# Four-layer transformer: differential, shared-KV, stick-breaking and forgetting attention with feed-forward blocks

A Trainium2 kernel in Tile, and a series of changes to it. Each change is traced through the code, then its result is given.

The kernel keeps the residual stream of 256 tokens by 1024 features in the SBUF tile `x` and runs four attention layers, each followed by a squared-ReLU or a convolutional gated feed-forward part. Weights are loaded from the sync queue into `raw` tiles and split into float32r parts `whi` and `wlo`, and `mm3` adds three partial products into PSUM. Projections and output accumulators share the PSUM tag `acc`, attention scores use `sc` and transposes use `tp`, and ScalarE and VectorE move the results back to SBUF. `Down` keeps four accumulators, two per token tile, open over all column groups of a feed-forward part and hands them to `finish` in its last `go`. Semaphores between engines come from the recorded tile dependencies, and when all slots of its tag are held, a new tile waits until an earlier tile of its tag has had its last use.

## The inputs

The reference program's inputs, by name, type and shape:

~~~text
x: float32 [1, 256, 1024]
mem: float32 [1, 256, 1024]
a_norm_attn: float32 [1, 1024]
a_w_in: float32 [1, 1024, 2560]
a_lambda: float32 [1, 4, 64]
a_subln: float32 [1, 128]
a_mem_norm: float32 [1, 1024]
a_w_mem_kv: float32 [1, 1024, 512]
a_w_out: float32 [1, 1024, 1024]
a_norm_mlp: float32 [1, 1024]
a_w_up: float32 [1, 1024, 4096]
a_w_down: float32 [1, 4096, 1024]
kv_norm: float32 [1024]
w_kv: float32 [1024, 1536]
b_norm_attn: float32 [1, 1024]
b_w_in: float32 [1, 1024, 1024]
b_mem_norm: float32 [1, 1024]
b_w_mem_kv: float32 [1, 1024, 512]
b_w_out: float32 [1, 1024, 1024]
b_norm_mlp: float32 [1, 1024]
b_w_up: float32 [1, 1024, 4096]
b_w_down: float32 [1, 4096, 1024]
final_norm: float32 [1024]
sb_pre_g_2: float32 [1, 1024]
sb_w_qkv_2: float32 [1, 1024, 3072]
sb_w_o_2: float32 [1, 1024, 1024]
sb_post_g_2: float32 [1, 1024]
kv_norm_g_2: float32 [1024]
w_kvf_2: float32 [1024, 2064]
b_f_2: float32 [16]
fox_pre_g_2: float32 [1, 1024]
fox_w_q_2: float32 [1, 1024, 1024]
fox_w_o_2: float32 [1, 1024, 1024]
fox_post_g_2: float32 [1, 1024]
ffn_pre_g_2: float32 [2, 1024]
w_up_2: float32 [2, 1024, 5632]
conv_w_2: float32 [2, 3, 5632]
conv_b_2: float32 [2, 5632]
w_down_2: float32 [2, 2816, 1024]
ffn_post_g_2: float32 [2, 1024]
~~~

## The kernel

This version passes the check below.

~~~python
import math
from contextlib import ExitStack
import numpy as np
import concourse.bass as bass
import concourse.tile as tile
from concourse import mybir
F32 = mybir.dt.float32
F32R = mybir.dt.float32r
AF = mybir.ActivationFunctionType
ALU = mybir.AluOpType
PSUM = bass.MemoryType.PSUM
S, D, P = 256, 1024, 128
NT = S // P
KC = D // P
SELF_W = 768
F1 = 4 * D
F2 = ((8 * D // 3 + 127) // 128) * 128
H2 = 16
NEG = -1e30
EPS = 1e-6
LAM_INIT = 0.8 - 0.6 * math.exp(-0.3 * 0)
CLAMP = 80.0
C_ID = 0
C_COS = C_ID + P
C_SIN = C_COS + 128
C_MASK = C_SIN + 128
C_STRICT = C_MASK + 256
C_TRI = C_STRICT + 256
C_ONE = C_TRI + P
C_N = C_ONE + 256
def const_table():
    c = np.zeros((P, C_N), np.float32)
    i = np.arange(P)
    c[:, C_ID:C_ID + P] = np.eye(P)
    half = 32
    inv = (1.0 / (np.float32(10000.0) ** (np.arange(half, dtype=np.float32) / half))).astype(np.float32)
    ang = np.arange(S, dtype=np.float32)[:, None] * inv[None, :]
    cos, sin = np.cos(ang).astype(np.float32), np.sin(ang).astype(np.float32)
    for t in range(NT):
        cc, ss = cos[t * P:(t + 1) * P], sin[t * P:(t + 1) * P]
        ct, st = np.concatenate([cc, cc], 1), np.concatenate([-ss, ss], 1)
        o = t * 64
        c[:, C_COS + o:C_COS + o + 64] = ct
        c[:, C_SIN + o:C_SIN + o + 64] = st
    c[:, C_MASK + P:C_MASK + 2 * P] = np.where(i[None, :] <= i[:, None], 0.0, NEG)
    c[:, C_STRICT + P:C_STRICT + 2 * P] = np.where(i[None, :] < i[:, None], 0.0, NEG)
    c[:, C_TRI:C_TRI + P] = np.where(i[:, None] <= i[None, :], 1.0, 0.0)
    c[:, C_ONE:C_ONE + 256] = 1.0
    return c
def body(ctx, tc, d, out):
    nc = tc.nc
    mm = nc.tensor.matmul
    act = nc.scalar.activation
    V = nc.vector
    cst = ctx.enter_context(tc.tile_pool(name="cst", bufs=1))
    wp = ctx.enter_context(tc.tile_pool(name="wp", bufs=1))
    ap_ = ctx.enter_context(tc.tile_pool(name="act", bufs=1))
    sm = ctx.enter_context(tc.tile_pool(name="sm", bufs=4))
    pp = ctx.enter_context(tc.tile_pool(name="pp", bufs=1, space=PSUM))
    W_BUFS, RAW_BUFS, T_BUFS = 10, 3, 8
    nc.scalar.preload_act_table_set("natural_log_exp_and_others")
    def t512(name):
        return ap_.tile([P, 512], F32, name=name, tag="t512", bufs=T_BUFS)
    def acc_tile():
        return pp.tile([P, 512], F32, name="acc", tag="acc", bufs=4)
    def tp_tile():
        return pp.tile([P, 4, P], F32, name="tp", tag="tp", bufs=2)
    def sc_tile():
        return pp.tile([P, 512], F32, name="sc", tag="sc", bufs=2)
    def bc_row(ap1d, n):
        return bass.AP(tensor=ap1d.tensor, offset=ap1d.offset, ap=[[0, P], [1, n]])
    def gbc(ap1d):
        g = ap_.tile([P, D], F32, name="gb", tag="gb", bufs=1)
        nc.gpsimd.dma_start(g, bc_row(ap1d, D))
        return g
    mem = ap_.tile([P, NT, D], F32, name="mem", tag="vt", bufs=1)
    x = cst.tile([P, NT, D], F32, name="x")
    con = cst.tile([P, C_N], F32, name="con")
    gr1 = t512("gr1")
    nc.scalar.dma_start(con[:, :P], d["con"][:, :P])
    for t in range(NT):
        nc.scalar.dma_start(mem[:, t], d["mem"][0, t * P:(t + 1) * P, :])
    early = ["a_mem_norm", "b_mem_norm", "a_norm_attn"]
    late = ["a_norm_mlp", "kv_norm", "b_norm_attn", "b_norm_mlp", "sb_pre_g_2", "kv_norm_g_2", "fox_pre_g_2",
            ("ffn_pre_g_2", 0), ("ffn_pre_g_2", 1)]
    def vec(n):
        if isinstance(n, tuple):
            return d[n[0]][n[1]]
        a = d[n]
        return a if len(a.shape) == 1 else a[0]
    for i, n in enumerate(early):
        nc.gpsimd.dma_start(gr1[i * KC:(i + 1) * KC, :P], vec(n).rearrange("(c p) -> c p", p=P))
    for t in range(NT):
        nc.gpsimd.dma_start(x[:, t], d["x"][0, t * P:(t + 1) * P, :])
    nc.gpsimd.dma_start(con[:, P:], d["con"][:, P:])
    ident = con[:, C_ID:C_ID + P]
    mhalf = cst.tile([P, 8], F32, name="mhalf")
    V.memset(mhalf, -0.5)
    gain = {}
    def to_columns(rows, n, dst):
        tp = tp_tile()
        nc.tensor.transpose(tp[:, 0, :n], rows[:n, :P], ident[:n, :n])
        V.tensor_copy(dst, tp[:, 0, :n])
    def gain_columns(rows, names, tag):
        g = cst.tile([P, len(names) * KC], F32, name=tag)
        to_columns(rows, len(names) * KC, g)
        for i, n in enumerate(names):
            gain[n] = g[:, i * KC:(i + 1) * KC]
    def load(kcs, segs):
        n = sum(s[2] for s in segs)
        r = wp.tile([P, 2048], F32, name="raw", tag="raw", bufs=RAW_BUFS)
        rv = r[:, :len(kcs) * n].rearrange("p (k n) -> p k n", n=n)
        o = 0
        for w, c0, m, _ in segs:
            wv = w.rearrange("(k p) n -> p k n", p=P)
            nc.sync.dma_start(rv[:, :, o:o + m], wv[:, kcs[0]:kcs[-1] + 1, c0:c0 + m])
            o += m
        return rv
    def split(rv, kcs, segs):
        K, n = rv.shape[1], rv.shape[2]
        per = max(1, 1024 // n)
        res = []
        for k0 in range(0, K, per):
            k1 = min(K, k0 + per)
            hi = wp.tile([P, 1024], F32R, name="whi", tag="whi", bufs=W_BUFS)
            lo = wp.tile([P, 1024], F32R, name="wlo", tag="wlo", bufs=W_BUFS)
            hv = hi[:, :(k1 - k0) * n].rearrange("p (k n) -> p k n", n=n)
            lv = lo[:, :(k1 - k0) * n].rearrange("p (k n) -> p k n", n=n)
            if segs[0][3] is None:
                act(hv, rv[:, k0:k1], AF.Copy)
                V.tensor_tensor(lv, rv[:, k0:k1], hv.bitcast(F32), op=ALU.subtract)
            else:
                for k in range(k0, k1):
                    o = 0
                    for i, (_, _, m, g) in enumerate(segs):
                        if i + 1 < len(segs) and segs[i + 1][3] is g:
                            continue
                        e = sum(s[2] for s in segs[:i + 1])
                        gk = g[:, kcs[k]:kcs[k] + 1]
                        act(hv[:, k - k0, o:e], rv[:, k, o:e], AF.Copy, scale=gk)
                        V.scalar_tensor_tensor(lv[:, k - k0, o:e], rv[:, k, o:e], gk,
                                               hv[:, k - k0, o:e].bitcast(F32), op0=ALU.mult, op1=ALU.subtract)
                        o = e
            for k in range(k0, k1):
                res.append((hv[:, k - k0], lv[:, k - k0]))
        return res
    def weights(segs):
        res = []
        for k0 in range(0, KC, 4):
            kcs = list(range(k0, k0 + 4))
            res += split(load(kcs, segs), kcs, segs)
        return res
    def rows(w, k):
        segs = [(w, 0, D, None)]
        return split(load([k, k + 1], segs), [k, k + 1], segs)
    def mm3(acc, a, b, start, stop):
        mm(acc, lhsT=a[0], rhs=b[0], start=start, stop=False)
        mm(acc, lhsT=a[0], rhs=b[1], start=False, stop=False)
        mm(acc, lhsT=a[1], rhs=b[0], start=False, stop=stop)
    def rstd_of(parts, n, width):
        ss = parts[0]
        for p in parts[1:]:
            s2 = sm.tile([P, n], F32, name="ss2")
            V.tensor_tensor(s2, ss, p, op=ALU.add)
            ss = s2
        ms = sm.tile([P, n], F32, name="ms")
        V.tensor_scalar(ms, ss, 1.0 / width, EPS, op0=ALU.mult, op1=ALU.add)
        r = sm.tile([P, n], F32, name="rstd", bufs=6)
        nc.gpsimd.tensor_tensor(r, ms, mhalf[:, :n], op=ALU.pow)
        return r
    def sumsq(src):
        ss = sm.tile([P, 1], F32, name="ss")
        junk = t512("junk")
        act(junk[:, :src.shape[1]], src, AF.Square, accum_out=ss)
        return ss
    def row_rstd(xt):
        return rstd_of([sumsq(xt[:, 0:512]), sumsq(xt[:, 512:1024])], 1, D)
    def yT_tiles():
        return (ap_.tile([P, KC, S], F32R, name="yTh", tag="yTh", bufs=2),
                ap_.tile([P, KC, S], F32R, name="yTl", tag="yTl", bufs=2))
    def to_T(dst, t, y, c0, g=None):
        n = y.shape[1] // P
        tp = tp_tile()
        for i in range(n):
            nc.tensor.transpose(tp[:, i, :], y[:, i * P:(i + 1) * P], ident)
        ts = slice(t * P, (t + 1) * P)
        if g is None:
            h, l = dst[0][:, c0:c0 + n, ts], dst[1][:, c0:c0 + n, ts]
            act(h, tp[:, :n], AF.Copy)
            V.tensor_tensor(l, tp[:, :n], h.bitcast(F32), op=ALU.subtract)
        else:
            for i in range(n):
                h, l = dst[0][:, c0 + i, ts], dst[1][:, c0 + i, ts]
                gk = g[:, c0 + i:c0 + i + 1]
                act(h, tp[:, i], AF.Copy, scale=gk)
                V.scalar_tensor_tensor(l, tp[:, i], gk, h.bitcast(F32), op0=ALU.mult, op1=ALU.subtract)
    def row_T(dst, t, xt, g=None, scale=None):
        for c in range(2):
            y = xt[:, c * 512:(c + 1) * 512]
            if scale is not None:
                ys = t512("y")
                V.tensor_scalar(ys, y, scale, None, op0=ALU.mult)
                y = ys
            to_T(dst, t, y, 4 * c, g)
    def tslice(yT, k, t):
        return (yT[0][:, k, t * P:(t + 1) * P], yT[1][:, k, t * P:(t + 1) * P])
    def proj(yT, segs, evac):
        ws = weights(segs)
        n = sum(s[2] for s in segs)
        for t in range(NT):
            acc = acc_tile()[:, :n]
            for k in range(KC):
                mm3(acc, tslice(yT, k, t), ws[k], k == 0, k == KC - 1)
            evac(t, acc)
    def eighth(r):
        r8 = sm.tile([P, 1], F32, name="r8")
        V.tensor_scalar(r8, r, 0.125, None, op0=ALU.mult)
        return r8
    def rope(acc, t, r, dst):
        n = acc.shape[1]
        h = n // 64
        a = acc.rearrange("p (h s e) -> p h s e", s=2, e=32)
        cb, sb = C_COS + t * 64, C_SIN + t * 64
        cos = con[:, cb:cb + 64][:, None, :].to_broadcast([P, h, 64])
        t1, t2 = t512("rp1")[:, :n], t512("rp2")[:, :n]
        t2v = t2.rearrange("p (h s e) -> p h s e", s=2, e=32)
        V.scalar_tensor_tensor(t1.rearrange("p (h e) -> p h e", e=64), acc.rearrange("p (h e) -> p h e", e=64), r,
                               cos, op0=ALU.mult, op1=ALU.mult)
        for s in range(2):
            sn = con[:, sb + 32 * s:sb + 32 * s + 32][:, None, :].to_broadcast([P, h, 32])
            V.scalar_tensor_tensor(t2v[:, :, s], a[:, :, 1 - s], r, sn, op0=ALU.mult, op1=ALU.mult)
        V.tensor_tensor(dst, t1, t2, op=ALU.add)
    def heads_T(z, dst, t, p0):
        n = z.shape[1] // P
        tp = tp_tile()
        for i in range(n):
            nc.tensor.transpose(tp[:, i, :], z[:, i * P:(i + 1) * P], ident)
        act(dst[p0 // 4][:, p0 % 4:p0 % 4 + n, t * P:(t + 1) * P], tp[:, :n], AF.Copy)
    def scores(qs, ks, t, nk):
        s = sc_tile()
        sv = s[:, :2 * nk].rearrange("p (c k) -> p c k", c=2)
        for c in range(2):
            mm(sv[:, c], lhsT=qs[c][:, t * P:(t + 1) * P], rhs=ks[c][:, :nk], start=True, stop=True)
        return sv
    def pairs(tile_, nk):
        return tile_[:, :2 * nk].rearrange("p (c k) -> p c k", c=2)
    def softmax_p(sv, causal, nk):
        p = pairs(t512("p"), nk)
        sums = sm.tile([P, 2], F32, name="sums")
        nm = sm.tile([P, 2], F32, name="nm")
        if causal:
            m = con[:, C_MASK + 256 - nk:C_MASK + 256]
            src = pairs(t512("e"), nk)
            for c in range(2):
                V.tensor_tensor_reduce(out=src[:, c], in0=sv[:, c], in1=m, scale=1.0, scalar=-3.0e38,
                                       op0=ALU.add, op1=ALU.max, accum_out=nm[:, c:c + 1])
        else:
            V.tensor_reduce(out=nm, in_=sv, op=ALU.max, axis=mybir.AxisListType.X)
            src = sv
        nn = sm.tile([P, 2], F32, name="nn")
        V.tensor_scalar(nn, nm, -1.0, None, op0=ALU.mult)
        for c in range(2):
            act(p[:, c], src[:, c], AF.Exp, bias=nn[:, c:c + 1], accum_out=sums[:, c:c + 1])
        r = sm.tile([P, 2], F32, name="rs")
        V.reciprocal(r, sums)
        return p, r
    def blocks_T(blocks):
        n = len(blocks)
        tp = tp_tile()
        for i, b in enumerate(blocks):
            nc.tensor.transpose(tp[:, i, :], b, ident)
        pT = t512("pT")[:, :n * P].rearrange("p (n k) -> p n k", k=P)
        act(pT, tp[:, :n], AF.Copy)
        return pT
    def times_v(p, nk, vs):
        nb = nk // P
        pT = blocks_T([p[:, c, b * P:(b + 1) * P] for c in range(2) for b in range(nb)])
        o = tp_tile()
        for c in range(2):
            for b in range(nb):
                mm(o[:, 0, c * 64:(c + 1) * 64], lhsT=pT[:, c * nb + b], rhs=vs[c](b), start=b == 0, stop=b == nb - 1)
        return o[:, 0].rearrange("p (c e) -> p c e", c=2)
    def soft_finish(sv, vs, causal, nk, dst):
        p, r = softmax_p(sv, causal, nk)
        o = times_v(p, nk, vs)
        V.tensor_tensor(dst, o, r[:, :, None].to_broadcast([P, 2, 64]), op=ALU.mult)
    def stick_finish(sv, vs, causal, nk, dst):
        a, b, n = pairs(t512("ka"), nk), pairs(t512("kb"), nk), pairs(t512("kn"), nk)
        m = con[:, C_STRICT + 256 - nk:C_STRICT + 256][:, None, :].to_broadcast([P, 2, nk])
        one = con[:, C_ONE:C_ONE + nk]
        V.tensor_tensor(a, sv, m, op=ALU.add)
        act(b, a, AF.Abs)
        act(b, b, AF.Exp, scale=-1.0)
        act(b, b, AF.Ln, bias=1.0)
        V.scalar_tensor_tensor(n, a, 0.0, b, op0=ALU.max, op1=ALU.add)
        for c in range(2):
            V.tensor_tensor_scan(out=b[:, c, ::-1], data0=one, data1=n[:, c, ::-1], initial=0.0,
                                 op0=ALU.mult, op1=ALU.add)
        V.tensor_tensor(n, a, b, op=ALU.subtract)
        act(b, n, AF.Exp)
        o = times_v(b, nk, vs)
        V.tensor_copy(dst, o)
    def quad(qT, kT, vcol, pr, t, causal, oT, c0, finish=soft_finish):
        nk = (t + 1) * P if causal else S
        on = t512("on")[:, :256]
        dv = on.rearrange("p (j c e) -> p j c e", c=2, e=64)
        svs = []
        for c in range(2):
            r = slice(c * 64, (c + 1) * 64)
            svs.append(scores([qT[pr // 4][r, pr % 4 + j] for j in range(2)],
                              [kT[pr // 4][r, pr % 4 + j] for j in range(2)], t, nk))
        for c in range(2):
            finish(svs[c], [lambda b, h=2 * (pr + j) + c: vcol(b, h) for j in range(2)], causal, nk, dv[:, :, c])
        to_T(oT, t, on, c0)
    def qk_tiles():
        return ([ap_.tile([P, 4, S], F32, name="qT", tag=f"q{i}", bufs=1) for i in range(2)],
                [ap_.tile([P, 4, S], F32, name="kT", tag=f"k{i}", bufs=1) for i in range(2)],
                ap_.tile([P, NT, D], F32, name="vt", tag="vt", bufs=1))
    def copy_to(dst, acc, scale):
        act(dst, acc, AF.Copy, scale=scale)
    class OutProj:
        def __init__(self, oT, w, order):
            self.oT, self.w, self.order, self.ws = oT, w, order, {}
        def run(self, t):
            a = [acc_tile() for _ in range(2)]
            for i, k in enumerate(self.order):
                if k not in self.ws:
                    k2 = k // 2 * 2
                    self.ws[k2], self.ws[k2 + 1] = rows(self.w, k2)
                for c in range(2):
                    b = tuple(h[:, c * 512:(c + 1) * 512] for h in self.ws[k])
                    mm3(a[c], tslice(self.oT, k, t), b, i == 0, i == KC - 1)
            return a
    def add_residual(t, a, scale=None):
        for c in range(2):
            xs = x[:, t, c * 512:(c + 1) * 512]
            if scale is None:
                V.tensor_tensor(xs, a[c], xs, op=ALU.add)
            else:
                V.scalar_tensor_tensor(xs, a[c], scale, xs, op0=ALU.mult, op1=ALU.add)
    def add_post(t, a, g, then=None):
        r = rstd_of([sumsq(a[0]), sumsq(a[1])], 1, D)
        for c in range(2):
            y = t512("py")
            V.scalar_tensor_tensor(y, a[c], r, g[:, c * 512:(c + 1) * 512], op0=ALU.mult, op1=ALU.mult)
            xs = x[:, t, c * 512:(c + 1) * 512]
            V.tensor_tensor(xs, y, xs, op=ALU.add)
            if then is not None:
                then(t, c)
    n_u = [0]
    def u_split(u):
        n_u[0] += 1
        hl = ap_.tile([P, 2, 512], F32R, name="u", tag=("q0", "q1", "k0", "k1")[n_u[0] % 4], bufs=1)
        hi, lo = hl[:, 0], hl[:, 1]
        act(hi, u, AF.Copy)
        V.tensor_tensor(lo, u, hi.bitcast(F32), op=ALU.subtract)
        return hi, lo
    def up_pair(yT, ws, o):
        s = sc_tile()
        for i in range(2):
            for k in range(KC):
                b = (yT[0][:, k, :], yT[1][:, k, :])
                a = tuple(h[:, o + i * P:o + (i + 1) * P] for h in ws[k])
                mm3(s[:, i * S:(i + 1) * S], a, b, k == 0, k == KC - 1)
        return s
    def up_tokens(yT, ws, f):
        pair = [None, None]
        for t in range(NT):
            acc = acc_tile()
            for k in range(KC):
                mm3(acc, tslice(yT, k, t), ws[k], k == 0, k == KC - 1)
            ut = t512("ut")
            act(ut, acc, f)
            tp = tp_tile()
            for i in range(4):
                nc.tensor.transpose(tp[:, i, :], ut[:, i * P:(i + 1) * P], ident)
            for j in range(2):
                if t == 0:
                    pair[j] = t512("ur")
                pv = pair[j].rearrange("p (i s) -> p i s", s=S)
                act(pv[:, :, t * P:(t + 1) * P], tp[:, 2 * j:2 * j + 2], AF.Copy)
        return pair
    class Down:
        def __init__(self, w, n, finish, keep=2):
            self.w, self.n, self.finish, self.keep = w, n, finish, keep
            self.pend, self.accs = [], None
        def put(self, u, j):
            self.pend.append((u, j))
            if len(self.pend) > 1 and self.pend[0][1] < self.n - self.keep:
                self.go([self.pend.pop(0)])
        def go(self, items, last=False):
            if self.accs is None:
                self.accs = [[acc_tile() for _ in range(2)] for _ in range(NT)]
            ws = [rows(self.w, 2 * j) for _, j in items]
            for t in range(NT):
                for (u, j), wd in zip(items, ws):
                    for i in range(2):
                        o = i * S + t * P
                        a = (u[0][:, o:o + P], u[1][:, o:o + P])
                        for c in range(2):
                            b = tuple(h[:, c * 512:(c + 1) * 512] for h in wd[i])
                            mm3(self.accs[t][c], a, b, j == 0 and i == 0, j == self.n - 1 and i == 1)
                if last:
                    self.finish(t, self.accs[t])
        def end(self):
            self.go(self.pend, last=True)
    def mlp(yT, w_up, w_down, finish):
        dn = Down(w_down, F1 // 256, finish)
        for g in range(F1 // 512):
            ws = weights([(w_up, g * 512, 512, None)])
            rs = up_tokens(yT, ws, AF.Relu) if g == 0 else [None, None]
            for j in range(2):
                r = rs[j]
                if r is None:
                    r = t512("r")
                    act(r, up_pair(yT, ws, j * 256), AF.Relu)
                u = t512("u")
                V.tensor_tensor(u, r, r, op=ALU.mult)
                dn.put(u_split(u), g * 2 + j)
        dn.end()
    def conv_ffn(yT, w_up, cw, cb, w_down, finish):
        nch = F2 // P
        dn = Down(w_down, nch // 2, finish)
        for g in range(nch // 2):
            ws = weights([(w_up, g * 256, 256, None), (w_up, F2 + g * 256, 256, None)])
            hs = up_tokens(yT, ws, AF.Copy) if g == 0 else [None, None]
            cs = []
            for j in range(2):
                s = hs[j]
                if s is None:
                    s = up_pair(yT, ws, j * 256)
                h = t512("cv")
                for i in range(2):
                    ch = j * nch + 2 * g + i
                    hi, pi = h[:, i * S:(i + 1) * S], s[:, i * S:(i + 1) * S]
                    act(hi, pi, AF.Identity, scale=cw(2, ch), bias=cb(ch))
                    for tap, sh in ((1, 1), (0, 2)):
                        V.scalar_tensor_tensor(hi[:, sh:], pi[:, :S - sh], cw(tap, ch), hi[:, sh:],
                                               op0=ALU.mult, op1=ALU.add)
                cs.append(h)
            gl = t512("gl")
            act(gl, cs[0], AF.Gelu_apprx_tanh)
            u = t512("u")
            V.tensor_tensor(u, gl, cs[1], op=ALU.mult)
            dn.put(u_split(u), g)
        dn.end()
    mkT, mv = {}, {}
    mT = yT_tiles()
    for t in range(NT):
        row_T(mT, t, mem[:, t])
    gain_columns(gr1, early, "g_early")
    mr = [row_rstd(mem[:, t]) for t in range(NT)]
    xT = yT_tiles()
    for t in range(NT):
        row_T(xT, t, x[:, t], gain["a_norm_attn"])
    xr = [row_rstd(x[:, t]) for t in range(NT)]
    def mem_kv(l):
        mkT[l] = [cst.tile([P, 2, S], F32, name="mkT" + l)]
        mv[l] = cst.tile([P, NT, 256], F32, name="mv" + l)
        def ev(t, acc):
            mk = t512("mk")
            copy_to(mk[:, :256], acc[:, :256], mr[t])
            copy_to(mv[l][:, t], acc[:, 256:], mr[t])
            heads_T(mk[:, :256], mkT[l], t, 0)
        proj(mT, [(d[l + "_w_mem_kv"][0], 0, 512, gain[l + "_mem_norm"])], ev)
    def mem_attend(l, qmT, t, oT):
        quad(qmT, mkT[l], lambda b, h: mv[l][:, b, h * 64:(h + 1) * 64], 0, t, False, oT, 6)
    mem_kv("a")
    mem_kv("b")
    gr2 = t512("gr2")
    for i, n in enumerate(late):
        nc.gpsimd.dma_start(gr2[i * KC:(i + 1) * KC, :P], vec(n).rearrange("(c p) -> c p", p=P))
    gain_columns(gr2, late, "g_late")
    nch2 = 2 * F2 // P
    conv = []
    for l in range(2):
        cr, ct = t512("cr"), cst.tile([P, 4 * nch2], F32, name=f"conv{l}")
        for h in range(2):
            for i in range(2):
                k = 2 * h + i
                src = d["conv_w_2"][l, k] if k < 3 else d["conv_b_2"][l]
                nc.gpsimd.dma_start(cr[i * nch2:(i + 1) * nch2, h * P:(h + 1) * P],
                                    src.rearrange("(c p) -> c p", p=P))
            to_columns(cr[:, h * P:(h + 1) * P], 2 * nch2, ct[:, 2 * h * nch2:2 * (h + 1) * nch2])
        conv.append(ct)
    lp = t512("lp")
    nc.gpsimd.dma_start(lp[:, :256], bc_row(d["a_lambda"], 256))
    lpv = lp[:, :256].rearrange("p (a e) -> p a e", e=64)
    lq = lp[:, 256:384].rearrange("p (a e) -> p a e", e=64)
    V.tensor_tensor(lq, lpv[:, 0:4:2], lpv[:, 1:4:2], op=ALU.mult)
    ls = sm.tile([P, 2], F32, name="ls")
    V.tensor_reduce(out=ls, in_=lq, op=ALU.add, axis=mybir.AxisListType.X)
    act(ls, ls, AF.Exp)
    nlam = cst.tile([P, 1], F32, name="nlam")
    V.scalar_tensor_tensor(nlam, ls[:, 1:2], -LAM_INIT, ls[:, 0:1], op0=ALU.add, op1=ALU.subtract)
    g08 = cst.tile([P, P], F32, name="g08")
    nc.gpsimd.dma_start(g08, bc_row(d["a_subln"], P))
    V.tensor_scalar(g08, g08, 1.0 - LAM_INIT, None, op0=ALU.mult)
    def layer_a(yT, rs):
        w = d["a_w_in"][0]
        qT, kT, v = qk_tiles()
        qmT = [cst.tile([P, 2, S], F32, name="qmT", tag="qmT")]
        oT = yT_tiles()
        r8 = [eighth(r) for r in rs]
        def qk(h):
            def f(t, acc):
                for q, dst, o in ((True, qT, 0), (False, kT, 256)):
                    z = t512("z")[:, :256]
                    rope(acc[:, o:o + 256], t, r8[t] if q else rs[t], z)
                    heads_T(z, dst, t, h)
            proj(yT, [(w, h * P, 256, None), (w, SELF_W + h * P, 256, None)], f)
        def v_qm(t, acc):
            copy_to(v[:, t, 0:256], acc[:, :256], rs[t])
            z = t512("z")[:, :256]
            V.tensor_scalar(z, acc[:, 256:], rs[t], 0.125, op0=ALU.mult, op1=ALU.mult)
            heads_T(z, qmT, t, 0)
        def v_rest(t, acc):
            copy_to(v[:, t, 256:768], acc, rs[t])
        def diff(h, t):
            nk = (t + 1) * P
            nb = t + 1
            svs = []
            for c in range(2):
                r = slice(c * 64, (c + 1) * 64)
                svs.append(scores([qT[h // 4][r, h % 4 + j] for j in range(2)],
                                  [kT[h // 4][r, h % 4 + j] for j in range(2)], t, nk))
            pr = [softmax_p(sv, True, nk) for sv in svs]
            nl = sm.tile([P, 2], F32, name="nl")
            V.tensor_scalar(nl, pr[1][1], nlam, None, op0=ALU.mult)
            on = t512("on")
            wt = pairs(t512("wt"), nk)
            for j in range(2):
                V.tensor_scalar(pr[1][0][:, j], pr[1][0][:, j], nl[:, j:j + 1], None, op0=ALU.mult)
                V.scalar_tensor_tensor(wt[:, j], pr[0][0][:, j], pr[0][1][:, j:j + 1], pr[1][0][:, j],
                                       op0=ALU.mult, op1=ALU.add)
            wT = blocks_T([wt[:, j, b * P:(b + 1) * P] for j in range(2) for b in range(nb)])
            o = tp_tile()
            for j in range(2):
                for b in range(nb):
                    mm(o[:, j], lhsT=wT[:, j * nb + b], rhs=v[:, b, (h + j) * P:(h + j + 1) * P],
                       start=b == 0, stop=b == nb - 1)
            ss = sm.tile([P, 2], F32, name="ssd")
            junk = t512("junk")
            for j in range(2):
                act(junk[:, :P], o[:, j], AF.Square, accum_out=ss[:, j:j + 1])
            rr = rstd_of([ss], 2, P)
            for j in range(2):
                V.scalar_tensor_tensor(on[:, j * P:(j + 1) * P], o[:, j], rr[:, j:j + 1], g08,
                                       op0=ALU.mult, op1=ALU.mult)
            to_T(oT, t, on[:, :256], h)
        qk(0)
        proj(yT, [(w, 2 * SELF_W, 256, None), (w, 3 * SELF_W, 256, None)], v_qm)
        qk(2)
        diff(0, 0)
        proj(yT, [(w, 2 * SELF_W + 256, 512, None)], v_rest)
        diff(0, 1)
        mem_attend("a", qmT, 0, oT)
        qk(4)
        mem_attend("a", qmT, 1, oT)
        for h in (2, 4):
            for t in range(NT):
                diff(h, t)
        return OutProj(oT, d["a_w_out"][0], [0, 1, 6, 7, 2, 3, 4, 5])
    def layer_b(yT, rs):
        wkv, wq = d["w_kv"], d["b_w_in"][0]
        gk, gq = gain["kv_norm"], gain["b_norm_attn"]
        qT, kT, v = qk_tiles()
        qmT = [cst.tile([P, 2, S], F32, name="qmT", tag="qmT")]
        oT = yT_tiles()
        r8 = [eighth(r) for r in rs]
        def qk(pr):
            def f(t, acc):
                for q, dst, o in ((False, kT, 0), (True, qT, 256)):
                    z = t512("z")[:, :256]
                    rope(acc[:, o:o + 256], t, r8[t] if q else rs[t], z)
                    heads_T(z, dst, t, pr)
            proj(yT, [(wkv, pr * P, 256, gk), (wq, pr * P, 256, gq)], f)
        def v_qm(t, acc):
            copy_to(v[:, t, 0:256], acc[:, :256], rs[t])
            z = t512("z")[:, :256]
            V.tensor_scalar(z, acc[:, 256:], rs[t], 0.125, op0=ALU.mult, op1=ALU.mult)
            heads_T(z, qmT, t, 0)
        def v_rest(t, acc):
            copy_to(v[:, t, 256:768], acc, rs[t])
        def at(pr, t):
            quad(qT, kT, lambda b, h: v[:, b, h * 64:(h + 1) * 64], pr, t, True, oT, pr)
        qk(0)
        proj(yT, [(wkv, SELF_W, 256, gk), (wq, SELF_W, 256, gq)], v_qm)
        qk(2)
        at(0, 0)
        proj(yT, [(wkv, SELF_W + 256, 512, gk)], v_rest)
        at(0, 1)
        mem_attend("b", qmT, 0, oT)
        qk(4)
        mem_attend("b", qmT, 1, oT)
        for pr in (2, 4):
            for t in range(NT):
                at(pr, t)
        return OutProj(oT, d["b_w_out"][0], [0, 1, 6, 7, 2, 3, 4, 5])
    def layer_sb(yT, rs):
        w = d["sb_w_qkv_2"][0]
        qT, kT, v = qk_tiles()
        oT = yT_tiles()
        def qk(pr):
            def f(t, acc):
                z = t512("z")
                V.tensor_scalar(z[:, :256], acc[:, :256], rs[t], 0.125, op0=ALU.mult, op1=ALU.mult)
                copy_to(z[:, 256:], acc[:, 256:], rs[t])
                heads_T(z[:, :256], qT, t, pr)
                heads_T(z[:, 256:], kT, t, pr)
            proj(yT, [(w, pr * P, 256, None), (w, D + pr * P, 256, None)], f)
        def vv(c):
            proj(yT, [(w, 2 * D + c * 512, 512, None)],
                 lambda t, acc: copy_to(v[:, t, c * 512:(c + 1) * 512], acc, rs[t]))
        def at(pr, t):
            quad(qT, kT, lambda b, h: v[:, b, h * 64:(h + 1) * 64], pr, t, True, oT, pr, stick_finish)
        qk(0)
        vv(0)
        at(0, 0)
        qk(2)
        at(0, 1)
        vv(1)
        at(2, 0)
        qk(4)
        at(2, 1)
        qk(6)
        for pr in (4, 6):
            for t in range(NT):
                at(pr, t)
        return OutProj(oT, d["sb_w_o_2"][0], list(range(KC)))
    def layer_fox(yT, rs):
        wkv, wq = d["w_kvf_2"], d["fox_w_q_2"][0]
        gk, gq = gain["kv_norm_g_2"], gain["fox_pre_g_2"]
        v = ap_.tile([P, NT, D], F32, name="vt", tag="vt", bufs=1)
        oT = yT_tiles()
        fc = cst.tile([P, NT, H2], F32, name="fc")
        lf = cst.tile([P, NT, H2], F32, name="lf")
        bf = cst.tile([P, H2], F32, name="bf")
        nc.gpsimd.dma_start(bf, bc_row(d["b_f_2"], H2))
        tri = con[:, C_TRI:C_TRI + P]
        one = con[:, C_ONE:C_ONE + P]
        def ev_f(t, acc):
            u = sm.tile([P, H2], F32, name="fu")
            V.scalar_tensor_tensor(u, acc, rs[t], bf, op0=ALU.mult, op1=ALU.add)
            a = sm.tile([P, H2], F32, name="fa")
            act(a, u, AF.Abs)
            act(a, a, AF.Exp, scale=-1.0)
            act(a, a, AF.Ln, bias=1.0)
            V.scalar_tensor_tensor(lf[:, t], u, 0.0, a, op0=ALU.min, op1=ALU.subtract)
            f = tp_tile()[:, 0, :H2]
            if t:
                mm(f, lhsT=one, rhs=lf[:, 0], start=True, stop=False)
            mm(f, lhsT=tri, rhs=lf[:, t], start=t == 0, stop=True)
            V.tensor_copy(fc[:, t], f)
        def vv(c):
            proj(yT, [(wkv, D + c * 512, 512, gk)],
                 lambda t, acc: copy_to(v[:, t, c * 512:(c + 1) * 512], acc, rs[t]))
        aug = {}
        def qk(g):
            for q in (True, False):
                tag = "q" if q else "k"
                aug[g, q] = ap_.tile([P, 4, S], F32, name="aug", tag=tag + str(g % 2), bufs=1)
            def f(t, acc):
                fcol = fc[:, t, g * 4:(g + 1) * 4]
                for q, o in ((False, 0), (True, 256)):
                    z = t512("z")[:, :264].rearrange("p (h e) -> p h e", e=66)
                    src = acc[:, o:o + 256].rearrange("p (h e) -> p h e", e=64)
                    if q:
                        V.tensor_scalar(z[:, :, 0:64], src, rs[t], 0.125, op0=ALU.mult, op1=ALU.mult)
                        V.tensor_copy(z[:, :, 64], fcol)
                        V.memset(z[:, :, 65], 1.0)
                    else:
                        copy_to(z[:, :, 0:64], src, rs[t])
                        V.memset(z[:, :, 64], 1.0)
                        V.tensor_scalar(z[:, :, 65], fcol, -1.0, None, op0=ALU.mult)
                    tp = tp_tile()
                    for i in range(4):
                        nc.tensor.transpose(tp[:66, i, :], z[:, i], ident)
                    act(aug[g, q][:66, :, t * P:(t + 1) * P], tp[:66], AF.Copy)
            proj(yT, [(wkv, g * 256, 256, gk), (wq, g * 256, 256, gq)], f)
        def at(g, t):
            nk = (t + 1) * P
            on = t512("on")[:, :256]
            for pr in range(2):
                sv = scores([aug[g, True][:66, 2 * pr + c] for c in range(2)],
                            [aug[g, False][:66, 2 * pr + c] for c in range(2)], t, nk)
                vs = [lambda b, h=4 * g + 2 * pr + c: v[:, b, h * 64:(h + 1) * 64] for c in range(2)]
                soft_finish(sv, vs, True, nk, on[:, pr * P:(pr + 1) * P].rearrange("p (c e) -> p c e", c=2))
            to_T(oT, t, on, 2 * g)
        proj(yT, [(wkv, 2 * D, H2, gk)], ev_f)
        qk(0)
        vv(0)
        at(0, 0)
        qk(1)
        at(0, 1)
        vv(1)
        at(1, 0)
        at(1, 1)
        qk(2)
        at(2, 0)
        at(2, 1)
        qk(3)
        at(3, 0)
        at(3, 1)
        return OutProj(oT, d["fox_w_o_2"][0], list(range(KC)))
    def before_mlp(op, g):
        yT, r2 = yT_tiles(), []
        for t in range(NT):
            add_residual(t, op.run(t))
            row_T(yT, t, x[:, t], g)
            r = row_rstd(x[:, t])
            s = sm.tile([P, 1], F32, name="r2", bufs=4)
            V.tensor_tensor(s, r, r, op=ALU.mult)
            r2.append(s)
        return yT, r2
    def run_mlp(l, op):
        yT, r2 = before_mlp(op, gain[l + "_norm_mlp"])
        nxt = {}
        def finish(t, a):
            if t == 0:
                nxt["yT"], nxt["r"] = yT_tiles(), []
            add_residual(t, a, r2[t])
            if l == "b":
                if t == 0:
                    nxt["g"] = gbc(d["final_norm"])
                r = row_rstd(x[:, t])
                V.scalar_tensor_tensor(x[:, t], x[:, t], r, nxt["g"], op0=ALU.mult, op1=ALU.mult)
            row_T(nxt["yT"], t, x[:, t], gain["sb_pre_g_2"] if l == "b" else None)
            nxt["r"].append(row_rstd(x[:, t]))
        mlp(yT, d[l + "_w_up"][0], d[l + "_w_down"][0], finish)
        return nxt["yT"], nxt["r"]
    def run_ffn(l, op, g_post):
        yT = yT_tiles()
        g = gbc(g_post)
        for t in range(NT):
            add_post(t, op.run(t), g)
            row_T(yT, t, x[:, t], gain["ffn_pre_g_2", l], row_rstd(x[:, t]))
        g2 = gbc(d["ffn_post_g_2"][l])
        nxt = {}
        def store(t, c):
            nc.sync.dma_start(out[0, t * P:(t + 1) * P, c * 512:(c + 1) * 512], x[:, t, c * 512:(c + 1) * 512])
        def finish(t, a):
            add_post(t, a, g2, store if l else None)
            if l == 0:
                if t == 0:
                    nxt["yT"], nxt["r"] = yT_tiles(), []
                row_T(nxt["yT"], t, x[:, t])
                nxt["r"].append(row_rstd(x[:, t]))
        nn = 2 * F2 // P
        ct = conv[l]
        conv_ffn(yT, d["w_up_2"][l], lambda tap, ch: ct[:, tap * nn + ch:tap * nn + ch + 1],
                 lambda ch: ct[:, 3 * nn + ch:3 * nn + ch + 1], d["w_down_2"][l], finish)
        return nxt.get("yT"), nxt.get("r")
    st = run_mlp("a", layer_a(xT, xr))
    st = run_mlp("b", layer_b(*st))
    st = run_ffn(0, layer_sb(*st), d["sb_post_g_2"][0])
    run_ffn(1, layer_fox(*st), d["fox_post_g_2"][0])
_INS = ["x", "mem", "a_norm_attn", "a_w_in", "a_lambda", "a_subln", "a_mem_norm", "a_w_mem_kv", "a_w_out",
        "a_norm_mlp", "a_w_up", "a_w_down", "kv_norm", "w_kv", "b_norm_attn", "b_w_in", "b_mem_norm",
        "b_w_mem_kv", "b_w_out", "b_norm_mlp", "b_w_up", "b_w_down", "final_norm", "sb_pre_g_2", "sb_w_qkv_2",
        "sb_w_o_2", "sb_post_g_2", "kv_norm_g_2", "w_kvf_2", "b_f_2", "fox_pre_g_2", "fox_w_q_2", "fox_w_o_2",
        "fox_post_g_2", "ffn_pre_g_2", "w_up_2", "conv_w_2", "conv_b_2", "w_down_2", "ffn_post_g_2"]
def kernel(**inputs):
    import concourse.bacc as bacc
    from concourse.bass_utils import run_bass_kernel_spmd
    nc = bacc.Bacc("TRN2", target_bir_lowering=False, num_devices=1)
    arrays, d = {}, {}
    for name in _INS:
        a = np.ascontiguousarray(inputs[name])
        arrays["in_" + name] = a
        d[name] = nc.dram_tensor("in_" + name, a.shape, mybir.dt.from_np(a.dtype), kind="ExternalInput").ap()
    con = const_table()
    arrays["in_con"] = con
    d["con"] = nc.dram_tensor("in_con", con.shape, F32, kind="ExternalInput").ap()
    out = nc.dram_tensor("out_h", (1, S, D), F32, kind="ExternalOutput").ap()
    with tile.TileContext(nc) as tc:
        with ExitStack() as ctx:
            body(ctx, tc, d, out)
    r = run_bass_kernel_spmd(nc, [arrays], core_ids=[0])
    return r.results[0]["out_h"]
~~~

## The check

Each version is built for the chip and then run in the instruction-level simulator with its race detector on. The run must end, and the outputs must be finite and agree with the reference within bounds. A version can fail by a data race (a PSUM bank conflict among them), a semaphore race, a deadlock, NaN or inf, wrong values, a read of memory that it has not written, or a refusal by the build. The simulator fills memory that was never written with NaN and refuses most reads of bytes that still belong to an earlier tile. Tile gives a tile its slot at its first write; tiles of one tag take their slots in the order in which the code first writes them, while other ready work may be reordered; a deadlock over slots is found when the kernel is built.

## Change 1, to the kernel above

~~~diff
--- before.py
+++ after.py
@@ -57,14 +57,19 @@
     ap_ = ctx.enter_context(tc.tile_pool(name="act", bufs=1))
     sm = ctx.enter_context(tc.tile_pool(name="sm", bufs=4))
     pp = ctx.enter_context(tc.tile_pool(name="pp", bufs=1, space=PSUM))
-    W_BUFS, RAW_BUFS, T_BUFS = 10, 3, 8
+    W_BUFS, RAW_BUFS, A_BUFS, T_BUFS, E_BUFS = 8, 3, 6, 2, 4
     nc.scalar.preload_act_table_set("natural_log_exp_and_others")
     def t512(name):
-        return ap_.tile([P, 512], F32, name=name, tag="t512", bufs=T_BUFS)
-    def acc_tile():
-        return pp.tile([P, 512], F32, name="acc", tag="acc", bufs=4)
-    def tp_tile():
-        return pp.tile([P, 4, P], F32, name="tp", tag="tp", bufs=2)
+        return ap_.tile([P, 512], F32, name=name, tag="ev", bufs=E_BUFS)
+    def a512(name, tag="at"):
+        return ap_.tile([P, 512], F32, name=name, tag=tag, bufs=A_BUFS if tag == "at" else T_BUFS)
+    def o256():
+        return ap_.tile([P, 256], F32, name="on", tag="on", bufs=3)
+    def acc_tile(i=0):
+        tag = ("acc", "pt", "po")[i]
+        return pp.tile([P, 512], F32, name="acc", tag=tag, bufs=1 if i else 2)
+    def tp_tile(tag="ht"):
+        return pp.tile([P, 4, P], F32, name="tp", tag=tag, bufs=2 if tag == "ht" else 1)
     def sc_tile():
         return pp.tile([P, 512], F32, name="sc", tag="sc", bufs=2)
     def bc_row(ap1d, n):
@@ -94,6 +99,7 @@
         nc.gpsimd.dma_start(x[:, t], d["x"][0, t * P:(t + 1) * P, :])
     nc.gpsimd.dma_start(con[:, P:], d["con"][:, P:])
     ident = con[:, C_ID:C_ID + P]
+    junk = cst.tile([P, 512], F32, name="junk")
     mhalf = cst.tile([P, 8], F32, name="mhalf")
     V.memset(mhalf, -0.5)
     gain = {}
@@ -170,7 +176,6 @@
         return r
     def sumsq(src):
         ss = sm.tile([P, 1], F32, name="ss")
-        junk = t512("junk")
         act(junk[:, :src.shape[1]], src, AF.Square, accum_out=ss)
         return ss
     def row_rstd(xt):
@@ -245,12 +250,12 @@
     def pairs(tile_, nk):
         return tile_[:, :2 * nk].rearrange("p (c k) -> p c k", c=2)
     def softmax_p(sv, causal, nk):
-        p = pairs(t512("p"), nk)
+        p = pairs(a512("e"), nk)
         sums = sm.tile([P, 2], F32, name="sums")
         nm = sm.tile([P, 2], F32, name="nm")
         if causal:
             m = con[:, C_MASK + 256 - nk:C_MASK + 256]
-            src = pairs(t512("e"), nk)
+            src = p
             for c in range(2):
                 V.tensor_tensor_reduce(out=src[:, c], in0=sv[:, c], in1=m, scale=1.0, scalar=-3.0e38,
                                        op0=ALU.add, op1=ALU.max, accum_out=nm[:, c:c + 1])
@@ -266,16 +271,16 @@
         return p, r
     def blocks_T(blocks):
         n = len(blocks)
-        tp = tp_tile()
+        tp = tp_tile("pt")
         for i, b in enumerate(blocks):
             nc.tensor.transpose(tp[:, i, :], b, ident)
-        pT = t512("pT")[:, :n * P].rearrange("p (n k) -> p n k", k=P)
+        pT = a512("pT", "pT")[:, :n * P].rearrange("p (n k) -> p n k", k=P)
         act(pT, tp[:, :n], AF.Copy)
         return pT
     def times_v(p, nk, vs):
         nb = nk // P
         pT = blocks_T([p[:, c, b * P:(b + 1) * P] for c in range(2) for b in range(nb)])
-        o = tp_tile()
+        o = tp_tile("po")
         for c in range(2):
             for b in range(nb):
                 mm(o[:, 0, c * 64:(c + 1) * 64], lhsT=pT[:, c * nb + b], rhs=vs[c](b), start=b == 0, stop=b == nb - 1)
@@ -285,24 +290,24 @@
         o = times_v(p, nk, vs)
         V.tensor_tensor(dst, o, r[:, :, None].to_broadcast([P, 2, 64]), op=ALU.mult)
     def stick_finish(sv, vs, causal, nk, dst):
-        a, b, n = pairs(t512("ka"), nk), pairs(t512("kb"), nk), pairs(t512("kn"), nk)
+        a, b = pairs(a512("ka"), nk), pairs(a512("kb"), nk)
         m = con[:, C_STRICT + 256 - nk:C_STRICT + 256][:, None, :].to_broadcast([P, 2, nk])
         one = con[:, C_ONE:C_ONE + nk]
         V.tensor_tensor(a, sv, m, op=ALU.add)
         act(b, a, AF.Abs)
         act(b, b, AF.Exp, scale=-1.0)
         act(b, b, AF.Ln, bias=1.0)
-        V.scalar_tensor_tensor(n, a, 0.0, b, op0=ALU.max, op1=ALU.add)
-        for c in range(2):
-            V.tensor_tensor_scan(out=b[:, c, ::-1], data0=one, data1=n[:, c, ::-1], initial=0.0,
+        V.scalar_tensor_tensor(b, a, 0.0, b, op0=ALU.max, op1=ALU.add)
+        for c in range(2):
+            V.tensor_tensor_scan(out=b[:, c, ::-1], data0=one, data1=b[:, c, ::-1], initial=0.0,
                                  op0=ALU.mult, op1=ALU.add)
-        V.tensor_tensor(n, a, b, op=ALU.subtract)
-        act(b, n, AF.Exp)
-        o = times_v(b, nk, vs)
+        nc.gpsimd.tensor_tensor(a, a, b, op=ALU.subtract)
+        act(a, a, AF.Exp)
+        o = times_v(a, nk, vs)
         V.tensor_copy(dst, o)
     def quad(qT, kT, vcol, pr, t, causal, oT, c0, finish=soft_finish):
         nk = (t + 1) * P if causal else S
-        on = t512("on")[:, :256]
+        on = o256()
         dv = on.rearrange("p (j c e) -> p j c e", c=2, e=64)
         svs = []
         for c in range(2):
@@ -322,7 +327,7 @@
         def __init__(self, oT, w, order):
             self.oT, self.w, self.order, self.ws = oT, w, order, {}
         def run(self, t):
-            a = [acc_tile() for _ in range(2)]
+            a = [acc_tile(c + 1 if t else 0) for c in range(2)]
             for i, k in enumerate(self.order):
                 if k not in self.ws:
                     k2 = k // 2 * 2
@@ -390,7 +395,7 @@
                 self.go([self.pend.pop(0)])
         def go(self, items, last=False):
             if self.accs is None:
-                self.accs = [[acc_tile() for _ in range(2)] for _ in range(NT)]
+                self.accs = [[acc_tile(c + 1 if t else 0) for c in range(2)] for t in range(NT)]
             ws = [rows(self.w, 2 * j) for _, j in items]
             for t in range(NT):
                 for (u, j), wd in zip(items, ws):
@@ -680,7 +685,7 @@
             proj(yT, [(wkv, g * 256, 256, gk), (wq, g * 256, 256, gq)], f)
         def at(g, t):
             nk = (t + 1) * P
-            on = t512("on")[:, :256]
+            on = o256()
             for pr in range(2):
                 sv = scores([aug[g, True][:66, 2 * pr + c] for c in range(2)],
                             [aug[g, False][:66, 2 * pr + c] for c in range(2)], t, nk)
~~~

The change splits the `t512` and PSUM tiles over several tags, shares one `junk`, and rewrites `softmax_p` and `stick_finish` to work in place. Two things are to be checked: whether the four accumulators that `Down.go` holds over `acc`, `pt` and `po` always find free slots, and whether `stick_finish` reads each value of `a` and `b` before it is overwritten.

`self.accs = [[acc_tile(c + 1 if t else 0) for c in range(2)] for t in range(NT)]` asks for two tiles of `acc` at t = 0 and one each of `pt` and `po` at t = 1. The slots are 2, 1 and 1; with `ht` 2 and `sc` 2 the pool fills eight banks. Earlier `acc` tiles of `up_tokens` end at `act(ut, acc, f)`, `pt` tiles of `blocks_T` at `act(pT, tp[:, :n], AF.Copy)`, `po` tiles of `times_v` at the write to `dst`, and those of `OutProj` in `add_residual` or `add_post`. While the four are open, `up_pair` writes `sc` and `to_T` writes `ht`. All four find slots. `OutProj` keeps its eight `whi` tiles over both t, exactly `W_BUFS` = 8, and `conv_ffn` uses two `cv` tiles, `gl` and `u`, which fit the four slots of `ev`.

In `stick_finish`, `V.scalar_tensor_tensor(b, a, 0.0, b, op0=ALU.max, op1=ALU.add)` replaces each element of `b` from that same element. The scan has one view, `b[:, c, ::-1]`, as `out` and `data1`, so each value is consumed at its own position and only the running sum carries on. The gpsimd subtraction reads `a` and the finished sums; after it, `act(a, a, AF.Exp)` and `times_v(a, nk, vs)` want the difference, not the old `a`.

Verdict: it passes the check.

Result: the version passed the check.

## Change 2, on top of change 1

~~~diff
--- before.py
+++ after.py
@@ -395,7 +395,7 @@
                 self.go([self.pend.pop(0)])
         def go(self, items, last=False):
             if self.accs is None:
-                self.accs = [[acc_tile(c + 1 if t else 0) for c in range(2)] for t in range(NT)]
+                self.accs = [[acc_tile() for _ in range(2)] for _ in range(NT)]
             ws = [rows(self.w, 2 * j) for _, j in items]
             for t in range(NT):
                 for (u, j), wd in zip(items, ws):
@@ -539,20 +539,19 @@
                 V.scalar_tensor_tensor(wt[:, j], pr[0][0][:, j], pr[0][1][:, j:j + 1], pr[1][0][:, j],
                                        op0=ALU.mult, op1=ALU.add)
             wT = blocks_T([wt[:, j, b * P:(b + 1) * P] for j in range(2) for b in range(nb)])
-            o = tp_tile()
+            o = tp_tile("po")
             for j in range(2):
                 for b in range(nb):
                     mm(o[:, j], lhsT=wT[:, j * nb + b], rhs=v[:, b, (h + j) * P:(h + j + 1) * P],
                        start=b == 0, stop=b == nb - 1)
             ss = sm.tile([P, 2], F32, name="ssd")
-            junk = t512("junk")
             for j in range(2):
                 act(junk[:, :P], o[:, j], AF.Square, accum_out=ss[:, j:j + 1])
             rr = rstd_of([ss], 2, P)
             for j in range(2):
                 V.scalar_tensor_tensor(on[:, j * P:(j + 1) * P], o[:, j], rr[:, j:j + 1], g08,
                                        op0=ALU.mult, op1=ALU.mult)
-            to_T(oT, t, on[:, :256], h)
+            to_T(oT, t, on, h)
         qk(0)
         proj(yT, [(w, 2 * SELF_W, 256, None), (w, 3 * SELF_W, 256, None)], v_qm)
         qk(2)
~~~

The change gives `Down` four default `acc_tile()` accumulators, moves the output of `diff` to the `po` tag, uses the shared `junk`, and passes `on` unsliced to `to_T`. Two things are to be checked: whether every column of `on` that `to_T` transposes in `diff` has been written and belongs to that head pair, and whether the accumulators `Down.go` holds together fit the slots of `acc`.

`on = t512("on")` in `diff` is 512 columns wide, and the loop over j writes `on[:, j * P:(j + 1) * P]` for j = 0 and 1, columns 0 to 255. `to_T` computes n = 512 // 128 = 4, so it transposes columns 256 to 511, which `diff` has not written, and stores them over blocks h + 2 and h + 3 of other heads. That is a fault of the run; slots are settled earlier, in the build.

All four tiles of `self.accs` now carry tag `acc`, which has two slots. The first `go` in `mlp` writes 12 matmuls for t = 0 into `self.accs[0]` and takes both; the first matmul for t = 1 needs a third. `self.accs[0]` is read only in `finish`, after the matmuls for j = 15. The t = 1 matmuls for j = 0, 1 and 2 keep two `whi` tiles each, 6 of 8. Group g = 2 needs four and gets two, and `up_pair` reads all four. No `u` for j = 4 appears, j = 15 is never reached, and neither `acc` slot is released.

Verdict: it deadlocks.

Result: the version deadlocked.

~~~text
DeadlockException: Deadlock detected!
Tile gb_7253 (needed by I-7254, InstDMACopy from kernel.py::79) is waiting for a slot of tag 'gb' (without tag= or offset=, a tile's tag is its name) of pool 'act' (bufs=1); all of that tag's slots are held by gb_6154.
Tile acc_1782 (needed by I-1806, InstMatmult from kernel.py::163) is waiting for a slot of tag 'acc' (without tag= or offset=, a tile's tag is its name) of pool 'pp' (bufs=2); all of that tag's slots are held by acc_1780, acc_1781.
Tile whi_2030 (needed by I-2032, InstActivation from kernel.py::136) is waiting for a slot of tag 'whi' (without tag= or offset=, a tile's tag is its name) of pool 'wp' (bufs=8); all of that tag's slots are held by whi_1786, whi_1790, whi_1896, whi_1900, whi_1986, whi_1990, whi_2020, whi_2024.
[cut]
~~~

## Change 3, to the kernel above

~~~diff
--- before.py
+++ after.py
@@ -57,14 +57,19 @@
     ap_ = ctx.enter_context(tc.tile_pool(name="act", bufs=1))
     sm = ctx.enter_context(tc.tile_pool(name="sm", bufs=4))
     pp = ctx.enter_context(tc.tile_pool(name="pp", bufs=1, space=PSUM))
-    W_BUFS, RAW_BUFS, T_BUFS = 10, 3, 8
+    W_BUFS, RAW_BUFS, A_BUFS, T_BUFS, E_BUFS = 8, 3, 6, 2, 4
     nc.scalar.preload_act_table_set("natural_log_exp_and_others")
     def t512(name):
-        return ap_.tile([P, 512], F32, name=name, tag="t512", bufs=T_BUFS)
-    def acc_tile():
-        return pp.tile([P, 512], F32, name="acc", tag="acc", bufs=4)
-    def tp_tile():
-        return pp.tile([P, 4, P], F32, name="tp", tag="tp", bufs=2)
+        return ap_.tile([P, 512], F32, name=name, tag="ev", bufs=E_BUFS)
+    def a512(name, tag="at"):
+        return ap_.tile([P, 512], F32, name=name, tag=tag, bufs=A_BUFS if tag == "at" else T_BUFS)
+    def o256():
+        return ap_.tile([P, 256], F32, name="on", tag="on", bufs=3)
+    def acc_tile(i=0):
+        tag = ("acc", "pt", "po")[i]
+        return pp.tile([P, 512], F32, name="acc", tag=tag, bufs=1 if i else 2)
+    def tp_tile(tag="ht"):
+        return pp.tile([P, 4, P], F32, name="tp", tag=tag, bufs=2 if tag == "ht" else 1)
     def sc_tile():
         return pp.tile([P, 512], F32, name="sc", tag="sc", bufs=2)
     def bc_row(ap1d, n):
~~~

The change redefines the pool helpers and buffer counts, adding `a512`, `o256` and optional PSUM tags, and leaves every call site as it was. Two things are to be checked: whether the `t512` tiles live together in attention and the feed-forward parts fit the four slots of `ev`, and whether the accumulators that `Down.go` keeps open together fit the slots of `acc`.

`t512` now gives tag `ev` with four slots. In `quad` with `stick_finish`, `on` is first written at the end of the first `finish`; in the second it lives beside `ka`, `kb` and `kn`, four tiles. `pT` is first written after `act(b, n, AF.Exp)`, when `ka` and `kn` have had their last reads. `up_tokens` holds two `ur` tiles and the next `ut`, three. These demands fit.

`acc_tile()` with i = 0 gives tag `acc` and `bufs=1 if i else 2`, two slots, while `Down.go` still builds `[[acc_tile() for _ in range(2)] for _ in range(NT)]`, four tiles. In the first `go` of `mlp` the matmuls for t = 0 take both slots, and the first matmul for t = 1 waits for one. A slot returns when `finish` reads `self.accs[0]`, behind the matmuls for j = 15. The waiting t = 1 matmuls of j = 0, 1 and 2 hold 3 × 2 of the 8 `whi` slots; `weights` for g = 2 places two of its four tiles, `up_pair` cannot complete, and j = 15 never comes. The circle is closed and the build deadlocks.

Verdict: it deadlocks.

Result: the version deadlocked.

~~~text
DeadlockException: Deadlock detected!
Tile gb_7314 (needed by I-7315, InstDMACopy from kernel.py::79) is waiting for a slot of tag 'gb' (without tag= or offset=, a tile's tag is its name) of pool 'act' (bufs=1); all of that tag's slots are held by gb_6191.
Tile acc_1799 (needed by I-1823, InstMatmult from kernel.py::162) is waiting for a slot of tag 'acc' (without tag= or offset=, a tile's tag is its name) of pool 'pp' (bufs=2); all of that tag's slots are held by acc_1797, acc_1798.
Tile whi_2047 (needed by I-2049, InstActivation from kernel.py::135) is waiting for a slot of tag 'whi' (without tag= or offset=, a tile's tag is its name) of pool 'wp' (bufs=8); all of that tag's slots are held by whi_1803, whi_1807, whi_1913, whi_1917, whi_2003, whi_2007, whi_2037, whi_2041.
[cut]
~~~

## Change 4, on top of change 1

~~~diff
--- before.py
+++ after.py
@@ -532,27 +532,26 @@
             pr = [softmax_p(sv, True, nk) for sv in svs]
             nl = sm.tile([P, 2], F32, name="nl")
             V.tensor_scalar(nl, pr[1][1], nlam, None, op0=ALU.mult)
-            on = t512("on")
-            wt = pairs(t512("wt"), nk)
+            on = o256()
+            wt = pr[0][0]
             for j in range(2):
                 V.tensor_scalar(pr[1][0][:, j], pr[1][0][:, j], nl[:, j:j + 1], None, op0=ALU.mult)
                 V.scalar_tensor_tensor(wt[:, j], pr[0][0][:, j], pr[0][1][:, j:j + 1], pr[1][0][:, j],
                                        op0=ALU.mult, op1=ALU.add)
             wT = blocks_T([wt[:, j, b * P:(b + 1) * P] for j in range(2) for b in range(nb)])
-            o = tp_tile()
+            o = tp_tile("po")
             for j in range(2):
                 for b in range(nb):
                     mm(o[:, j], lhsT=wT[:, j * nb + b], rhs=v[:, b, (h + j) * P:(h + j + 1) * P],
                        start=b == 0, stop=b == nb - 1)
             ss = sm.tile([P, 2], F32, name="ssd")
-            junk = t512("junk")
             for j in range(2):
                 act(junk[:, :P], o[:, j], AF.Square, accum_out=ss[:, j:j + 1])
             rr = rstd_of([ss], 2, P)
             for j in range(2):
                 V.scalar_tensor_tensor(on[:, j * P:(j + 1) * P], o[:, j], rr[:, j:j + 1], g08,
                                        op0=ALU.mult, op1=ALU.mult)
-            to_T(oT, t, on[:, :256], h)
+            to_T(oT, t, on, h)
         qk(0)
         proj(yT, [(w, 2 * SELF_W, 256, None), (w, 3 * SELF_W, 256, None)], v_qm)
         qk(2)
~~~

The change makes `diff` take `on` from `o256`, write `wt` over the first softmax tile, put `o` under the `po` tag, and use the shared `junk`. Two things are to be checked: whether each column of `pr[0][0]` is read for the last time by the instruction that overwrites it, and whether the single `po` slot is free whenever `diff` first writes `o`.

`wt = pr[0][0]` makes the output and the first input of the `V.scalar_tensor_tensor` on `wt[:, j]` the same view. It scales each element by `pr[0][1][:, j:j + 1]`, adds the matching element of `pr[1][0][:, j]` and stores it where it came from. Index j = 0 covers columns 0 to nk - 1 and j = 1 columns nk to 2nk - 1, so the first write leaves the second's input intact. The row sums were already taken in `softmax_p` through `accum_out`, and the next reader, `blocks_T`, wants the mixed weights. Each old value has its last read in the instruction that replaces it.

Tag `po` has one slot. An `o` of `times_v` ends at the multiplication into `dst` in `soft_finish` or the copy into `dst` in `stick_finish`, and the `po` accumulators of `OutProj.run` and `Down.go` end in `add_residual` or `add_post`. An `o` of `diff` is read by two `AF.Square` activations and then by the two writes to `on`, which need `rr`; `rstd_of` builds `rr` from `sm` tiles and the constant `mhalf`. Those two writes fill all 256 columns of `o256()`, and `to_T` then transposes into `ht`. Each holder reaches its last reader without another `po` tile, so the slot is free for the next `o`.

Verdict: it passes the check.

Result: the version passed the check.

## Change 5, on top of change 4

~~~diff
--- before.py
+++ after.py
@@ -307,7 +307,7 @@
         V.tensor_copy(dst, o)
     def quad(qT, kT, vcol, pr, t, causal, oT, c0, finish=soft_finish):
         nk = (t + 1) * P if causal else S
-        on = o256()
+        on = t512("on")[:, :256]
         dv = on.rearrange("p (j c e) -> p j c e", c=2, e=64)
         svs = []
         for c in range(2):
@@ -327,7 +327,7 @@
         def __init__(self, oT, w, order):
             self.oT, self.w, self.order, self.ws = oT, w, order, {}
         def run(self, t):
-            a = [acc_tile(c + 1 if t else 0) for c in range(2)]
+            a = [acc_tile() for _ in range(2)]
             for i, k in enumerate(self.order):
                 if k not in self.ws:
                     k2 = k // 2 * 2
@@ -395,7 +395,7 @@
                 self.go([self.pend.pop(0)])
         def go(self, items, last=False):
             if self.accs is None:
-                self.accs = [[acc_tile(c + 1 if t else 0) for c in range(2)] for t in range(NT)]
+                self.accs = [[acc_tile() for _ in range(2)] for _ in range(NT)]
             ws = [rows(self.w, 2 * j) for _, j in items]
             for t in range(NT):
                 for (u, j), wd in zip(items, ws):
~~~

The change takes `on` in `quad` from `t512` and gives `OutProj.run` and `Down` default `acc_tile()` accumulators instead of ones spread over three tags. Two things are to be checked: whether the accumulators that `Down.go` keeps until `finish` fit the slots of `acc`, and whether `ev` has slots enough while `on` stays live across both `finish` calls of `quad`.

`self.accs` is now four default `acc_tile()` tiles, and i = 0 selects tag `acc` with two slots. In `mlp`, n is F1 // 256 = 16, and `finish` receives `self.accs[0]` only in the last `go`, behind the matmuls for j = 15. The first `go` writes 12 matmuls for t = 0 and takes both slots; the t = 1 matmul on `self.accs[1][0]` then has none. Its `rows` operands stay held, two `whi` tiles per j: for j = 0, 1 and 2 that is 6 of `W_BUFS` = 8. `weights` for g = 2 wants four and places two, while `up_pair` runs k = 0 to 7 over all four. No `u` for j = 4 is made, so j = 15 never reaches `self.accs[0]`, `finish` never reads it, and its two slots stay taken.

`on` in `quad` lives from the first `finish` to `to_T`. In between, `softmax_p` and `stick_finish` write tag `at` and `blocks_T` writes tag `pT`, so `on` takes one of the four `ev` slots. That place holds; the circle in `Down.go` stops the build.

Verdict: it deadlocks.

Result: the version deadlocked.

~~~text
DeadlockException: Deadlock detected!
Tile gb_7235 (needed by I-7236, InstDMACopy from kernel.py::79) is waiting for a slot of tag 'gb' (without tag= or offset=, a tile's tag is its name) of pool 'act' (bufs=1); all of that tag's slots are held by gb_6136.
Tile acc_1764 (needed by I-1788, InstMatmult from kernel.py::163) is waiting for a slot of tag 'acc' (without tag= or offset=, a tile's tag is its name) of pool 'pp' (bufs=2); all of that tag's slots are held by acc_1762, acc_1763.
Tile whi_2012 (needed by I-2014, InstActivation from kernel.py::136) is waiting for a slot of tag 'whi' (without tag= or offset=, a tile's tag is its name) of pool 'wp' (bufs=8); all of that tag's slots are held by whi_1768, whi_1772, whi_1878, whi_1882, whi_1968, whi_1972, whi_2002, whi_2006.
[cut]
~~~
